# A change to a kernel

A Trainium2 kernel in raw Bass. Each change is traced through the code before it is run; then its result is given, and at the end why.

## The inputs

From the reference program:

~~~python
D_MODEL = 1024
BATCH = 1
SEQ = 128
DEPTH = 1
DEC_BATCH = 1
DEC_SEQ = 1024
PAST_LEN = 128
GRID_W = 64
MLA_HEADS = 8
QK_NOPE = 64
QK_ROPE = 32
V_DIM = 64
Q_LORA = 384
KV_LORA = 256
ROPE_BASE = 10000.0
Q_BLOCK = 128
HG_HEADS = 4
HG_DK = 128
HG_DV = 128
HG_WIDTH = HG_HEADS * HG_DV
HG_CHUNK = 16
D_FF = 2816
CONV_W = 3
EPS = 1e-6
IN_SPLITS = [Q_LORA, KV_LORA, QK_ROPE,
             HG_HEADS * HG_DK,
             HG_HEADS * HG_DK,
             HG_HEADS * HG_DK,
             HG_WIDTH,
             HG_WIDTH,
             D_MODEL,
             D_MODEL]
D_IN = sum(IN_SPLITS)
kernel_name = 'mla_hgrn2_convglu_prefix_diffusion_step'
_drawn_inputs = setup_inputs
def setup_inputs(seed: int = 0) -> dict:
    key = jax.random.key(seed)
    ks = iter(jax.random.split(key, 40))
    def nrm(shape, scale):
        return jax.random.normal(next(ks), shape, jnp.float32) * scale
    def gain(shape):
        return 1.0 + nrm(shape, 0.02)
    D = D_MODEL
    return {
        'x_prompt': nrm((BATCH, SEQ, D), 1.0),
        'x_sample': nrm((DEC_BATCH, DEC_SEQ, D), 1.0),
        'cache_ckv': nrm((DEC_BATCH, DEPTH, PAST_LEN, KV_LORA), 1.0),
        'cache_krope': nrm((DEC_BATCH, DEPTH, PAST_LEN, QK_ROPE), 1.0),
        'state_hgrn_fwd': nrm((DEC_BATCH, DEPTH, HG_HEADS, HG_DK, HG_DV), 0.3),
        'state_hgrn_bwd': nrm((DEC_BATCH, DEPTH, HG_HEADS, HG_DK, HG_DV), 0.3),
        'c': nrm((DEC_BATCH, D), 1.0),
        'c_ctx': nrm((D,), 1.0),
        'w_mod': nrm((DEPTH, D, 6 * D), D ** -0.5),
        'b_mod': nrm((DEPTH, 6 * D), 0.01),
        'g_mix': gain((DEPTH, D)),
        'w_in': nrm((DEPTH, D, D_IN), D ** -0.5),
        'g_q': gain((DEPTH, Q_LORA)),
        'w_uq': nrm((DEPTH, Q_LORA, MLA_HEADS * (QK_NOPE + QK_ROPE)), Q_LORA ** -0.5),
        'g_kv': gain((DEPTH, KV_LORA)),
        'w_ukv': nrm((DEPTH, KV_LORA, MLA_HEADS * (QK_NOPE + V_DIM)), KV_LORA ** -0.5),
        'w_mla_o': nrm((DEPTH, MLA_HEADS * V_DIM, D), (MLA_HEADS * V_DIM) ** -0.5),
        'lb_param': nrm((DEPTH + 1, 2, HG_HEADS * HG_DK), 0.5),
        'g_hg': gain((DEPTH, HG_WIDTH)),
        'w_hg_o': nrm((DEPTH, HG_WIDTH, D), HG_WIDTH ** -0.5),
        'w_out': nrm((DEPTH, D, D), D ** -0.5),
        'g_ffn': gain((DEPTH, D)),
        'w_ffn_in': nrm((DEPTH, D, 2 * D_FF), D ** -0.5),
        'conv_w': nrm((DEPTH, CONV_W, D_FF), CONV_W ** -0.5),
        'conv_b': nrm((DEPTH, D_FF), 0.01),
        'w_ffn_out': nrm((DEPTH, D_FF, D), D_FF ** -0.5),
        'g_final': gain((D,)),
    }
def setup_inputs(seed=0):
    import zlib
    import numpy as np
    out = dict(_drawn_inputs(seed))
    spreads = {}
    factors = {'cache_ckv': 8.0,
     'cache_krope': 8.0,
     'state_hgrn_fwd': 49.656,
     'state_hgrn_bwd': 49.599,
     'b_mod': 3.693,
     'g_mix': 3.286,
     'g_q': 8.0,
     'g_kv': 8.585,
     'g_hg': 8.0,
     'g_ffn': 4.082,
     'conv_b': 36.405,
     'g_final': 7.73}
    for name, (base, spread) in spreads.items():
        noise = np.random.default_rng([zlib.crc32(name.encode()), seed]).standard_normal(out[name].shape)
        drawn = base * np.exp(spread * noise) if base else spread * noise
        out[name] = jnp.asarray(drawn.astype(out[name].dtype))
    for name, factor in factors.items():
        out[name] = (out[name] * factor).astype(out[name].dtype)
    return out
~~~

## The kernel

This version passes the check below. Parts that the changes do not touch are left out, as marked.

~~~python
import numpy as np
import concourse.bass as bass
from concourse import mybir
from contextlib import ExitStack
F32 = mybir.dt.float32
F32R = mybir.dt.float32r
I32 = mybir.dt.int32
ACT = mybir.ActivationFunctionType
ALU = mybir.AluOpType
AX = mybir.AxisListType
P = 128
D = 1024
KD = D // P
TL, TC = 1024, 128
NT = TL + TC
TILES = NT // P
CH, NCH = 384, 3
# ... lines 18 to 37 left out
    at, out = 0, {}
# ... lines 39 to 44 left out
class Arena:
    def __init__(self, nc, offset):
        self.nc, self.at = nc, offset
    def __call__(self, name, shape, dtype=F32):
        size = int(np.prod(shape[1:])) * 4
        t = self.nc.alloc_sbuf_tensor_at(name, list(shape), dtype, offset=self.at)
        self.at += (size + 31) // 32 * 32
        return t
class Signals:
    def __init__(self, nc, ctx, prefix):
        self.nc, self.prefix, self.all = nc, prefix, []
        ctx.callback(self.clear)
    def __call__(self, name):
        self.all.append(self.nc.alloc_semaphore(f"{self.prefix}_{name}"))
        return self.all[-1]
    def clear(self):
        self.nc.clear_and_free_semaphores(self.all)
# ... lines 62 to 64 left out
class WeightStream:
    def __init__(self, nc, arena, sems, tag):
        self.nc = nc
        self.raw = [arena(f"{tag}_w_raw{s}", [P, KD, P]) for s in range(2)]
        self.hi = [arena(f"{tag}_w_hi{s}", [P, KD, P], F32R) for s in range(2)]
        self.lo = [arena(f"{tag}_w_lo{s}", [P, KD, P], F32R) for s in range(2)]
        self.loaded = [sems(f"w_loaded{s}") for s in range(2)]
        self.hi_ready = sems("w_hi_ready")
        self.lo_ready = sems("w_lo_ready")
        self.used = sems("w_used")
    def load(self, sp, c, s, pairs, free=True):
# ... lines 76 to 90 left out
def gemm_chunk(pe, psum, w_hi, w_lo, x_hi, x_lo, kts, before=None):
# ... lines 92 to 103 left out
class Norm:
    def __init__(self, arena, sems, tag, cst, kts, width, rb=None):
        self.cst, self.kts, self.width = cst, kts, width
        self.sq = [arena(f"{tag}_sq{i}", [P, NT]) for i in range(2)]
        self.acc = arena(f"{tag}_acc", [P, NT])
        self.stat = arena(f"{tag}_stat", [P, CH])
        self.rb = arena(f"{tag}_rb", [P, NT]) if rb is None else rb
        self.sq_ready = sems(f"{tag}_sq_ready")
        self.acc_ready = sems(f"{tag}_acc_ready")
        self.sums_ready = sems(f"{tag}_sums_ready")
        self.std_ready = sems(f"{tag}_std_ready")
        self.rstd_ready = sems(f"{tag}_rstd_ready")
        self.rbp_ready = sems(f"{tag}_rbp_ready")
        self.rb_ready = sems(f"{tag}_rb_ready")
# ... lines 118 to 147 left out
    def act_broadcast(self, act, psum3):
        act.wait_ge(self.rbp_ready, 1)
        act.activation(tok3(self.rb[:, :]), psum3[:, 0:NCH, 0:CH], ACT.Copy).then_inc(self.rb_ready, 1)
class Constants:
    def __init__(self, arena):
        self.ident = arena("ident", [P, P])
        self.ones = arena("ones", [P, P])
        self.eps = arena("eps", [P, 8])
        self.cols_a = arena("cols_a", [P, NA])
        self.cols_b = arena("cols_b", [P, NB])
        self.mod = arena("mod", [P, 48, 2])
        self.gain_mix = arena("gain_mix", [P, KD, 2])
        self.gain_ffn = arena("gain_ffn", [P, KD, 2])
        self.lb = arena("lb", [P, 8])
        self.lb1 = arena("lb1", [P, 8])
# ... lines 163 to 172 left out
class LowRank:
    def __init__(self, nc, offset):
        keep = Arena(nc, offset)
        self.q_at = offset
        self.qn_hi, self.qn_lo = keep("qn_hi", [P, 3, NT], F32R), keep("qn_lo", [P, 3, NT], F32R)
        self.c_hi, self.c_lo = keep("ckv_hi", [P, 2, NK], F32R), keep("ckv_lo", [P, 2, NK], F32R)
        self.k_at = keep.at
        self.k_hi = [keep(f"k_hi{e}", [P, NK], F32R) for e in range(2)]
        self.k_lo = [keep(f"k_lo{e}", [P, NK], F32R) for e in range(2)]
        self.rope = keep("rope", [P, NT])
        self.end = keep.at
        self.pqkv = keep("pqkv", [P, 5, NT])
        self.rb_q = Arena(nc, keep.at)("rb_q", [P, NT])
        self.pkr, self.key = keep("pkr", [P, NT]), keep("key", [P, NK])
        self.out_ckv, self.out_kr = keep("out_ckv", [P, KVL]), keep("out_kr", [P, ROPE])
        self.sig_at = keep.at
H_STREAMS = (("f", 1), ("b", 2), ("v", 3), ("q", 0), ("o", 4))
GATE_CHUNKS = 2 * KD
LOW_CHUNKS = (("kv", 0), ("kv", 1), ("kr", 0), ("pq", 0), ("pq", 1), ("pq", 2))
def chunk_order():
    heads = [[(kind, h) for kind, _ in H_STREAMS] for h in range(HH)]
    gates = [("g", n) for n in range(GATE_CHUNKS)]
# ... lines 195 to 198 left out
CHUNKS = chunk_order()
TOTAL = len(CHUNKS)
SLOTS = NCH * TOTAL
# ... lines 202 to 206 left out
def slot_kind(s):
    return CHUNKS[s // NCH][0]
# ... lines 209 to 212 left out
        if slot_kind(s) in ("q", "o", "g"):
# ... lines 214 to 220 left out
SIG_RING = 3
SIG_USE = sigmoid_uses()
# ... lines 223 to 225 left out
        if slot_kind(s) in BY_DVE_KINDS:
# ... lines 227 to 236 left out
    at = {s: [] for s in range(SLOTS)}
# ... lines 238 to 281 left out
def sibling_view(t, first, n, b):
    base = t[:, 0, first:first + n]
    return bass.AP(base.tensor, base.offset, [base.ap[0], [2 * b, n // (2 * b)], [NT + b, 2], [1, b]])
def halves(t, plane, g, b):
    v = t[:, plane, g * CH:(g + 1) * CH].rearrange("p (n h b) -> p n h b", h=2, b=b)
    return v[:, :, 0, :], v[:, :, 1, :]
def block_totals(t, plane, g, b):
    n = CH // (2 * b)
# ... lines 290 to 293 left out
QK = KD // QUARTERS
TAKEN_BY_ACT = (5, 11, 17)
# ... lines 296 to 302 stand in the diff
        first = Arena(nc, base)
        x_rows = [first(f"x_rows{t}", [P, D]) for t in range(TILES)]
        assert first.at <= base + KD * NT * 4
        first = Arena(nc, base + KD * NT * 4)
# ... lines 307 to 310 left out
        assert first.at <= base + 2 * KD * NT * 4
        first = Arena(nc, upper)
# ... lines 313 to 337 left out
        orow = Arena(nc, rows_at)("ostat", [P, CH])
        lbt = early("lbt", [P, 24])
        assert early.at <= low.sig_at - 2 * NT * 4 - KD * 32 * 4
        over = Arena(nc, early_end)
        w_mod = [over(f"s2_w_mod{i}", [P, KD, 512]) for i in range(2)]
        w2_hi = Arena(nc, early_end - NT * 4)("w_chunk2_hi", [P, KD, P], F32R)
        w2_lo = over("w_chunk2_lo", [P, KD, P], F32R)
        assert first_end <= over.at - KD * P * 4 and over.at <= w_mod_end
        k_tok = Arena(nc, early_end)("k_tok", [P, 2, TILES, P])
        osq = kd
        sigt = [Arena(nc, low.sig_at + i * CH * 4)(f"sig{i}", [P, CH]) for i in range(SIG_RING)]
        pqkv, pkr, key, rope = low.pqkv, low.pkr, low.key, low.rope
        norm_kv = Norm(Arena(nc, low.q_at), sems, "nkv", cst, 2, KVL)
        norm_q = Norm(Arena(nc, low.q_at), sems, "nq", cst, 3, QL, low.rb_q)
        small = Arena(nc, low.q_at + 5 * NT * 4)
        ckv_rows, kr_rows = small("ckv_rows", [P, KVL]), small("kr_rows", [P, 96])
        ckv_t = small("ckv_t", [P, 2, PAST])
# ... lines 355 to 361 stand in the diff
        cc_clear, silu_ready, cc_ready, lb_exp, lb_step = sems("cc_clear"), sems("silu_ready"), sems("cc_ready"), sems("lb_exp"), sems("lb_step")
        x_loaded, sq_done, x_std, x_rstd = [sems(f"x_loaded{t}") for t in range(TILES)], sems("x_sq"), sems("x_std"), sems("x_rstd")
        xs_ready, xt_ps = sems("x_scaling_ready"), sems("x_transposed")
# ... lines 365 to 367 left out
        h_y, h_hi_ready, h_lo_ready = sems("h_y"), sems("h_hi_ready"), sems("h_lo_ready")
# ... lines 369 to 422 left out
        with nc.Block() as block:
            @block.sync
            def _(sp):
                def load(c):
                    s = c % 2
                    if CHUNKS[c][0] == "kr":
# ... lines 429 to 436 left out
                                 .rearrange("(k p) n -> p k n", p=P)).then_inc(wm_loaded[n % 2], 16)
                def store_gate(s):
# ... lines 439 to 444 stand in the diff
                def item(kind, h):
                    if kind == "L" and h == 0:
# ... lines 447 to 462 left out
                    if kind == "up_load":
                        sp.wait_ge(q_split_done, 1)
                        sp.wait_ge(ckv_out_t, 1)
                        sp.dma_start(up.raw[:, :, :], io["w_ukv"].rearrange("(k p) n -> p k n", p=P)).then_inc(up_loaded, 16)
# ... lines 467 to 484 left out
                for s in range(SLOTS):
# ... lines 486 to 494 left out
                    if s > 0 and slot_kind(s - 1) == "g":
# ... lines 496 to 505 left out
                    if s == LOW_FIRST + 16:
                        sp.wait_ge(outs, 1)
                        sp.dma_start(io["new_krope"], out_kr[:, :]).then_inc(stored, 16)
# ... lines 509 to 516 stand in the diff
                sp.wait_ge(stored, 32)
            @block.tensor
            def _(pe):
                def product(s, k, n):
                    c, j = divmod(s, NCH)
                    wx, hx = ((0, h_hi), (0, h_lo), (1, h_hi))[n]
                    return pe.matmul(slot_bank(s), weights(c)[wx][:, k, :], hx[:, k, j * CH:(j + 1) * CH],
# ... lines 524 to 528 left out
                def x_tile(t):
                    pe.wait_ge(xs_ready, t + 1)
# ... lines 531 to 564 left out
                def first_chunks(k):
                    if k == 0:
                        x_t_done(pe)
                    pe.wait_ge(h_lo_ready, k + 1)
# ... lines 569 to 606 left out
                def item(kind, h, lv):
# ... lines 608 to 611 left out
                    if kind == "T":
# ... lines 613 to 616 left out
                        pe.wait_ge(by_act, FREED[NCH * CHUNKS.index(("v", h)) + NCH - 1][1])
# ... lines 618 to 623 left out
                    if kind == "L":
                        for g in range(3):
                            n = 3 * lv + g
                            if lv == 0:
                                if g == 0:
                                    pe.wait_ge(kd_ready, h + 1)
                                    pe.wait_ge(f_step, 3 * h + 3)
                                    pe.wait_ge(by_dve, FREED[NCH * CHUNKS.index(("q", h)) + NCH - 1][1])
# ... lines 632 to 767 left out
            def _(act):
# ... lines 769 to 783 left out
                def evict(s):
# ... lines 785 to 799 left out
                    else:
                        u, before, stores = SIG_USE[s]
                        if before is not None:
                            if slot_kind(before) == "g":
                                act.wait_ge(g_stored[u % SIG_RING], 16 * (stores - (kind == "g")))
# ... lines 805 to 946 left out
            def _(pool):
                def item(kind, h, lv):
# ... lines 949 to 953 left out
                    if kind == "K":
# ... lines 955 to 965 left out
                        for g in range(3):
# ... lines 967 to 969 left out
                            lower, _ = halves(kk, 0, g, b)
                            _, of_upper = block_totals(tot[lv - 1], 0, g, b)
                            pool.tensor_tensor(lower, lower, of_upper, ALU.mult)
                            _, upper = halves(kk, 1, g, b)
                            of_lower, _ = block_totals(tot[lv - 1], 1, g, b)
# ... lines 975 to 1011 left out
            def _(dve):
                def evict(s):
# ... lines 1014 to 1016 left out
                    if kind == "q":
                        u, _, _ = SIG_USE[s]
# ... lines 1019 to 1022 left out
                    elif kind == "o":
                        u, _, _ = SIG_USE[s]
# ... lines 1025 to 1040 left out
                def item(kind, h, lv):
# ... lines 1042 to 1062 left out
                    if kind == "L":
# ... lines 1064 to 1068 left out
                        for g in range(3):
# ... lines 1070 to 1080 left out
                            lower, _ = halves(qd, 0, g, b)
                            _, of_upper = block_totals(tot[lv - 1], 1, g, b)
                            dve.tensor_tensor(lower, lower, of_upper, ALU.mult)
                            _, upper = halves(qd, 1, g, b)
                            of_lower, _ = block_totals(tot[lv - 1], 0, g, b)
# ... lines 1086 to 1110 left out
                    if kind == "O":
                        for g in range(3):
                            cols = slice(g * CH, (g + 1) * CH)
                            dve.wait_ge(osq_ready, 3 * h + g + 1)
                            if g == 0:
                                dve.wait_ge(by_dve, FREED[NCH * CHUNKS.index(("o", h)) + NCH - 1][1])
# ... lines 1117 to 1180 left out
                def x_scale(t):
# ... lines 1182 to 1186 left out
                    dve.tensor_scalar(scaling[t % 3][:, :], cst.ident[:, :], rstat[:, 2, t:t + 1], None, ALU.mult).then_inc(xs_ready, 1)
# ... lines 1188 to 1209 left out
                def affine(k):
                    if k >= 2:
                        dve.wait_ge(h_lo_ready, k - 1)
# ... lines 1213 to 1216 left out
                def split_h(k):
                    dve.wait_ge(h_hi_ready, k + 1)
                    dve.tensor_tensor(h_lo[:, k, :], y[k % 2][:, :], h_hi[:, k, :], ALU.subtract).then_inc(h_lo_ready, 1)
# ... lines 1220 to 1291 left out
class HeadTops:
    def __init__(self, sems, low, cst, q_hi, tops, maxima, mx_hi, mx_lo, banks, order):
        self.low, self.cst, self.banks = low, cst, banks
        self.q_hi, self.tops, self.maxima, self.mx_hi, self.mx_lo = q_hi, tops, maxima, mx_hi, mx_lo
        self.order = order
        self.at = {item: n for n, item in enumerate(order)}
        self.full, self.taken = sems("tops_full"), sems("tops_taken")
        self.max_step, self.mx_hi_ready, self.mx_lo_ready = sems("max_step"), sems("mx_hi_ready"), sems("mx_lo_ready")
    def pe(self, pe, h, kind, u):
# ... lines 1301 to 1303 left out
        ps, low, q = self.banks[n % 2], self.low, self.q_hi[h % 2]
# ... lines 1305 to 1348 left out
class UpWeights:
    def __init__(self, nc, offset):
        arena = Arena(nc, offset)
        self.raw = arena("ukv_raw", [P, 2, D])
        self.k_hi, self.k_lo = arena("uk_hi", [P, 2, 512], F32R), arena("uk_lo", [P, 2, 512], F32R)
        self.v_hi, self.v_lo = arena("uv_hi", [P, 2, 512], F32R), arena("uv_lo", [P, 2, 512], F32R)
        self.end = arena.at
# ... lines 1356 to 1365 left out
class MergeHome:
    def __init__(self, nc, below, upper, end):
        kb = KD // 2
        late = Arena(nc, below)
        self.y = [late(f"merge_y{i}", [P, NT]) for i in range(2)]
        self.den = [late(f"o_den{i}", [P, NT]) for i in range(2)]
        self.wo_raw = [late("wo_raw_m0", [P, D])]
        self.den9, self.rden9 = late("den9_last", [P, TILES]), late("rden9_last", [P, TILES])
        assert late.at <= upper
        here = Arena(nc, upper)
        self.rows = [here(f"o_rows{i}", [P, NT]) for i in range(2)]
        self.w_raw = [here(f"s6_w_raw{s}", [P, kb, P]) for s in range(2)]
        self.w_hi = [here(f"s6_w_hi{s}", [P, kb, P], F32R) for s in range(2)]
        self.w_lo = [here(f"s6_w_lo{s}", [P, kb, P], F32R) for s in range(2)]
        self.gates = [here(f"merge_gates{i}", [P, NT]) for i in range(2)]
        self.ready_end = here.at
        mla_hi, mla_lo = here("mla_hi", [P, kb, NT], F32R), here("mla_lo", [P, kb, NT], F32R)
        self.wo_raw.append(here("wo_raw_m1", [P, D]))
        assert here.at <= end
        last = Arena(nc, end)
        self.x_hi = [last("hg_hi", [P, kb, NT], F32R), mla_hi]
        self.x_lo = [last("hg_lo", [P, kb, NT], F32R), mla_lo]
        assert last.at <= HIGH
        top = Arena(nc, HIGH - 32 - kb * 2 * D * 4)
        self.wo_hi = [top(f"wo_hi{k}", [P, D], F32R) for k in range(kb)]
        self.wo_lo = [top(f"wo_lo{k}", [P, D], F32R) for k in range(kb)]
        self.top = HIGH - 32 - kb * 2 * D * 4
def stage_attention(nc, io, cst, sems, psum, lower, more, low, up, home):
    sems.prefix = "s4"
    X_HEAD = 3
    x_loaded, x_hi_ready, x_lo_ready = [sems(f"x_loaded{i}") for i in range(2)], sems("x_hi_ready"), sems("x_lo_ready")
    w_loaded, w_hi_ready, w_lo_ready, g_loaded = sems("w_loaded"), sems("w_hi_ready"), sems("w_lo_ready"), sems("g_loaded")
    assert home.ready_end <= low.k_at
    vst_hi = [more(f"vst_hi{i}", [P, 512], F32R) for i in range(3)]
    vst_lo = [more(f"vst_lo{i}", [P, 512], F32R) for i in range(3)]
    v_uses = [len(range(i, 10, V_RING)) for i in range(V_RING)]
    q_at = lower.at
    q_hi = [lower(f"q_hi{e}", [P, NT], F32R) for e in range(2)]
    q_lo = [lower(f"q_lo{e}", [P, NT], F32R) for e in range(2)]
    qf = lower("qf", [P, NT])
    v_hi, v_lo = [None, None], [None, None]
    v_hi[0], v_lo[0] = lower("v_hi0", [P, 10, P], F32R), lower("v_lo0", [P, 10, P], F32R)
    tops, maxima = lower("att_tops", [P, 8, 3]), lower("att_maxima", [P, TILES])
    mx_hi, mx_lo = lower("mx_hi", [P, P], F32R), lower("mx_lo", [P, P], F32R)
    den9, rden9 = [lower(f"den9_{i}", [P, TILES]) for i in range(2)], [lower(f"rden9_{i}", [P, TILES]) for i in range(2)]
# ... lines 1411 to 1433 left out
    top = HeadTops(sems, low, cst, q_hi, tops, maxima, mx_hi, mx_lo, ps_m, tops_order)
# ... lines 1435 to 1460 left out
    def walk(unit, item):
# ... lines 1462 to 1480 left out
        for h in range(HEADS):
            for kind, u in HEAD_ITEMS:
# ... lines 1483 to 1496 left out
                        item("S", u - 10, h + 1)
                else:
                    item(kind, u, h)
    def sync(sp):
        sp.dma_start(uq_raw[:, :, :], io["w_uq"].rearrange("(k p) n -> p k n", p=P)).then_inc(uq_loaded, 16)
        def unit(kind, x, u):
            n = B_AT[kind, x, u]
            if kind == "k" and u == 2:
                sp.wait_ge(u_dve, n + 1)
# ... lines 1506 to 1512 left out
        def load_k(h):
# ... lines 1514 to 1517 left out
            for dst, name in ((low.k_hi, "k_hi"), (low.k_lo, "k_lo")):
# ... lines 1519 to 1566 left out
        def load_merge(k):
            if k == 0:
                sp.wait_ge(u_full, len(B_UNITS))
            if k < KD // 2:
                if k >= 2:
                    sp.wait_ge(x_lo_ready, k - 1)
                sp.dma_start(home.rows[k % 2][:, :], io["o_hg"][k * P:(k + 1) * P, :]).then_inc(x_loaded[k % 2], 16)
                return
            w = io["w_hg_o"].rearrange("(k p) n -> p k n", p=P)
            for c in range(2):
                sp.dma_start(home.w_raw[c][:, :, :], w[:, :, c * P:(c + 1) * P]).then_inc(w_loaded, 16)
            for c in range(2):
                sp.dma_start(home.gates[c][:, :], io["gates"][(KD + c) * P:(KD + c + 1) * P, :]).then_inc(g_loaded, 16)
        def store(h):
            sp.wait_ge(o_read, 2 * h + 2)
            sp.dma_start(io["o_mla"][h * P:(h + 1) * P, :], o_raw[h % 2][:, :]).then_inc(o_stored[h % 2], 16)
        walk(unit, item)
    def tensor(pe):
# ... lines 1585 to 1608 left out
        def item(kind, u, h):
# ... lines 1610 to 1617 left out
            if kind == "S":
# ... lines 1619 to 1627 left out
                parts = ((low.k_hi, q_hi), (low.k_hi, q_lo), (low.k_lo, q_hi))
# ... lines 1629 to 1638 left out
            if kind == "V":
# ... lines 1640 to 1654 left out
                parts = ((v_hi, p_hi), (v_hi, p_lo), (v_lo, p_hi))
# ... lines 1656 to 1665 left out
    def scalar(act):
# ... lines 1667 to 1709 left out
        def item(kind, u, h):
# ... lines 1711 to 1744 left out
            if kind == "X" and u < KD // 2:
# ... lines 1746 to 1749 left out
                act.activation(home.x_hi[0][:, u, :], home.rows[u % 2][:, :], ACT.Copy).then_inc(x_hi_ready, 1)
            if kind == "X" and u == KD // 2:
                act.wait_ge(w_loaded, 32)
                for c in range(2):
                    act.activation(home.w_hi[c][:, :, :], home.w_raw[c][:, :, :], ACT.Copy).then_inc(w_hi_ready, 1)
# ... lines 1755 to 1861 left out
def stage_merge(nc, io, cst, sems, psum, home, m_hi, m_lo, partial, att):
    sems.prefix = "s6"
    KB = KD // 2
    x_hi, x_lo, w_raw, w_hi, w_lo = home.x_hi, home.x_lo, home.w_raw, home.w_hi, home.w_lo
    rows, den, gates, y = home.rows, home.den, home.gates, home.y
    wo_loaded, wo_hi_ready, wo_lo_ready = [sems(f"wo_loaded{i}") for i in range(2)], sems("wo_hi_ready"), sems("wo_lo_ready")
    psum = [psum[:, 4 * i:4 * i + 4, :] for i in range(2)]
# ... lines 1869 to 1877 left out
    def sync(sp):
# ... lines 1879 to 1885 left out
        def load_gate(c):
# ... lines 1887 to 1889 left out
            sp.dma_start(gates[c % 2][:, :], io["gates"][at:at + P, :]).then_inc(g_loaded[c % 2], 16)
# ... lines 1891 to 1901 left out
        def load_wo(k):
            if k >= 2:
                sp.wait_ge(wo_lo_ready, k - 1)
            sp.dma_start(home.wo_raw[k % 2][:, :], io["w_out"][k * P:(k + 1) * P, :]).then_inc(wo_loaded[k % 2], 16)
# ... lines 1906 to 1911 left out
        at = (HEADS - 1) * P
        sp.dma_start(home.den9[:, :], io["o_mla"][at:at + 1, :].rearrange("o (p n) -> (o p) n", n=TILES)).then_inc(last_loaded, 16)
# ... lines 1914 to 1929 left out
    def scalar(act):
# ... lines 1931 to 1937 left out
        def split_wo(k):
            act.wait_ge(wo_loaded[k % 2], 16 * (k // 2 + 1))
            act.wait_ge(bank_ps, 3 * KD)
            act.activation(home.wo_hi[k][:, :], home.wo_raw[k % 2][:, :], ACT.Copy).then_inc(wo_hi_ready, 1)
# ... lines 1942 to 1991 left out
    def vector(dve):
# ... lines 1993 to 1999 left out
        def split_wo(k):
            dve.wait_ge(wo_hi_ready, k + 1)
            dve.tensor_tensor(home.wo_lo[k][:, :], home.wo_raw[k % 2][:, :], home.wo_hi[k][:, :], ALU.subtract).then_inc(wo_lo_ready, 1)
        def gate_chunk(c):
# ... lines 2004 to 2008 left out
            for j in range(NCH):
# ... lines 2010 to 2012 left out
                dve.tensor_tensor(dst, psum[c % 2][:, j, 0:CH], gates[c % 2][:, cols], ALU.mult).then_inc(gated, 1)
# ... lines 2014 to 2016 left out
        dve.wait_ge(att["gates"], 32)
        dve.wait_ge(last_loaded, 16)
        dve.reciprocal(home.rden9[:, :], home.den9[:, :]).then_inc(last_inverse, 1)
# ... lines 2020 to 2029 left out
PAIRS = DFF // P // 2
GEMMS = 2 * PAIRS
X_RING = 3
# ... lines 2033 to 2038 left out
HT = P // 2
SENT = TILES - 2
PART_TILES = ((0, 5), (5, TILES))
ORDER = (1, 2, 6, 3, 7, 4, 5)
# ... lines 2043 to 2057 left out
    return max(count_of(i, q, b, ORDER) for b in range(2))
# ... lines 2059 to 2061 left out
def stage_out_ffn(nc, io, cst, sems, psum, base, m_hi, m_lo, h_hi, h_lo, home, merge):
    sems.prefix = "s8"
# ... lines 2064 to 2073 left out
    xs_at = first.at
# ... lines 2075 to 2093 left out
    def extra(arena, n, lo):
        (extra_lo if lo else extra_hi)[n] = arena(f"extra_{'lo' if lo else 'hi'}{n}", [P, TILES, KB2, HT], F32R)
    here = Arena(nc, after_h)
# ... lines 2097 to 2102 left out
    slot6_at = here.at
    slot(here, 6)
# ... lines 2105 to 2112 stand in the diff
    slot(here, 7)
    assert here.at <= y_at
    here = Arena(nc, y_at)
    raw1_at = here.at
    raw.append(here("ffn_raw1", [P, 2, KD, P]))
    assert here.at <= gt1_at
# ... lines 2119 to 2121 left out
    assert here.at <= raw0_at
    here = Arena(nc, e_at)
    conv = [here(f"conv{i}", [P, NT]) for i in range(2)]
    s_raw[7] = here("s_raw7", [P, KB2, P])
    here = Arena(nc, home.top)
# ... lines 2127 to 2132 left out
    here = Arena(nc, base)
# ... lines 2134 to 2140 left out
    for i, at in enumerate((raw0_at, raw1_at)):
# ... lines 2142 to 2146 left out
    for i, at in enumerate((slot6_at, slot4_at)):
# ... lines 2148 to 2150 left out
    here = Arena(nc, home.top)
# ... lines 2152 to 2155 left out
    here = Arena(nc, slot1_at + 2 * D * 4)
# ... lines 2157 to 2159 left out
    here = Arena(nc, after_h)
    x1_back = [here(f"x1_back{i}", [P, HALF]) for i in range(4)]
    assert here.at <= slot1_at
    here = Arena(nc, back_at)
    x1_back += [here(f"x1_back{i}", [P, HALF]) for i in range(4, 6)]
    assert here.at <= slot6_at
    here = Arena(nc, x1_at)
    x2 = [here(f"x2_{i}", [P, D]) for i in range(3)]
    assert here.at <= slot7_at
    here = Arena(nc, e_at)
# ... lines 2170 to 2187 left out
    x_loaded, x1_stored = [sems(f"x_loaded{i}") for i in range(X_RING)], [sems(f"x1_stored{i}") for i in range(X_RING)]
    o_ps, o_gated, o_added = sems("out_product"), sems("out_gated"), sems("out_added")
    o_half = sems("out_weights_free")
    sq_done, std_done, rstd_done, xs_ready = sems("sq_done"), sems("std_done"), sems("rstd_done"), sems("xs_ready")
    t_ps, y_ready, h_hi_ready, h_lo_ready = sems("transposed"), sems("y_ready"), sems("h_hi_ready"), sems("h_lo_ready")
# ... lines 2193 to 2195 left out
    x_ready = {(n, b): sems(f"extra_loaded{n}_{b}") for n in range(3) for b in range(2)}
# ... lines 2197 to 2224 left out
    def wait_source(engine, i, q):
        if q in (1, 2, 4):
            engine.wait_ge(raw_loaded[i % 2], 32 * (i // 2 + 1))
        else:
            engine.wait_ge(s_ready, 5 * i + 2 + S_ORDER.index(q))
    def operand(k, q, lo, b):
        a, z = PART_TILES[b]
        if q in (6, 7, 4):
            t = (extra_lo if lo else extra_hi)[(6, 7, 4).index(q)]
            return t[:, a:z, k, :]
        x, half = {1: (0, 0), 2: (1, 0), 3: (1, 1), 5: (0, 1)}[q]
        t = h_lo if lo else h_hi
        return t[:, KB2 * x + k, :].rearrange("p (t h s) -> p t h s", h=2, s=HT)[:, a:z, half, :]
    def sync(sp):
        def load_wo(k):
            n = k - WO_HERE
            if n >= WO_RING:
                sp.wait_ge(wo_lo_ready, n - WO_RING + 1)
# ... lines 2243 to 2253 stand in the diff
            sp.wait_ge(e_lo_ready, t + 1)
            for n, src in enumerate((e_hi, e_lo)):
                sp.dma_start(io["extra"][n * 3 * P:(n + 1) * 3 * P, t * KB2 * HT:(t + 1) * KB2 * HT].rearrange("(o p) n -> p o n", p=P),
                             src[t % 2][:, :, :, :].rearrange("p o k s -> p o (k s)").bitcast(F32)).then_inc(e_stored[t % 2], 16)
        def load_extra(n, b, lo):
# ... lines 2259 to 2261 left out
            sp.dma_start(dst[n][:, a:z, :, :].rearrange("p t k s -> p (t k s)").bitcast(F32),
                         io["extra"][row:row + P, a * KB2 * HT:z * KB2 * HT]).then_inc(x_ready[n, b], 16)
# ... lines 2264 to 2268 left out
        def load_step(j):
            p, k = divmod(j, KO)
            s = raw_slot(j)
            if j < 2:
                sp.wait_ge(w_lo_ready, 7 * (GEMMS - 1 + j))
            elif j < 4:
                sp.wait_ge(product, 14 * GEMMS)
# ... lines 2276 to 2306 left out
        for t in range(TILES - 1):
            sp.wait_ge(o_added, t + 1)
            sp.dma_start(io["x1"][t * P:(t + 1) * P, :], x1[t % X_RING][:, :]).then_inc(x1_stored[t % X_RING], 16)
            if t + X_RING < TILES:
                sp.wait_ge(x1_stored[t % X_RING], 16 * (t // X_RING + 1))
                sp.wait_ge(xs_ready, t + 1)
# ... lines 2313 to 2328 left out
        sp.dma_start(io["x1"][t * P:(t + 1) * P, :], x1[t % X_RING][:, :]).then_inc(x1_stored[t % X_RING], 16)
        sp.wait_ge(e_stored[(SENT - 1) % 2], 32 * ((SENT - 1) // 2 + 1))
# ... lines 2331 to 2338 stand in the diff
            if i % 2 == 0 and i >= 2:
                store_u(i // 2 - 1)
# ... lines 2341 to 2360 left out
    def split_weight(act, i, q):
        wait_source(act, i, q)
        if i == 0:
            if q in (1, 2):
                act.wait_ge(wo_lo_ready, KD - WO_HERE)
            elif q == 6:
                act.wait_ge(o_half, 1)
            elif q == 3:
                act.wait_ge(o_ps, O_UNITS)
            elif q == 7:
                act.wait_ge(t_ps, 2 * (TILES - 1))
            else:
                act.wait_ge(o_gated, O_UNITS)
        else:
            act.wait_ge(product, product_count(i - 1, q))
        act.activation(w_hi[q][:, :, :], weight_source(i, q), ACT.Copy).then_inc(w_hi_ready, 1)
    def scalar(act):
# ... lines 2378 to 2385 left out
        def square_rows(t):
            act.wait_ge(o_added, t + 1)
            act.activation(xs[t % 2][:, :], x1[t % X_RING][:, :], ACT.Square, accum_out=stat[:, 0, t:t + 1]).then_inc(sq_done, 1)
        def affine(t):
            g = group(t)
            act.wait_ge(t_ps, 2 * t + 2)
            if t >= 2:
                act.wait_ge(h_lo_ready, t - 1)
# ... lines 2394 to 2398 left out
        def h_split(t):
            act.wait_ge(t_ready, t + 1)
            act.activation(h_hi[:, :, t * P:(t + 1) * P], y[t % 2][:, :, :], ACT.Copy).then_inc(h_hi_ready, 1)
# ... lines 2402 to 2410 left out
        def copy(i, b):
            act.wait_ge(product, count_of(i, 1, b, ORDER))
            if i == 0:
                act.wait_ge(xs_ready, TILES - 1)
                act.wait_ge(x1_stored[0], 16 * TILES // X_RING)
            else:
                act.wait_ge(posted, count_of(i - 1, 6, b, POSTED))
            act.activation(p1[:, part_cols(b)], acc(i, 1, b), ACT.Copy).then_inc(copied, 1)
# ... lines 2419 to 2421 left out
        def split_step(j):
# ... lines 2423 to 2425 left out
            if j == 0:
                act.wait_ge(product, product_count(GEMMS - 1, 1))
            elif j == 1:
                act.wait_ge(product, product_count(GEMMS - 1, 3))
# ... lines 2430 to 2432 left out
            if j == 0:
                act.wait_ge(product, product_count(GEMMS - 1, 6))
            elif j == 1:
                act.wait_ge(product, product_count(GEMMS - 1, 4))
# ... lines 2437 to 2559 left out
    def tensor(pe):
# ... lines 2561 to 2568 left out
        def transposes(t):
            pe.wait_ge(xs_ready, t + 1)
            for half in range(2):
# ... lines 2572 to 2576 left out
                last.then_inc(t_ps, 1)
# ... lines 2578 to 2590 left out
        def strassen(i, q, b):
            pe.wait_ge(w_lo_ready, 7 * i + ORDER.index(q) + 1)
            if i == 0:
                pe.wait_ge(h_lo_ready, 5 if b == 0 else TILES)
                if q in (6, 7, 4):
                    pe.wait_ge(x_ready[(6, 7, 4).index(q), b], 32)
# ... lines 2597 to 2620 left out
        def unit_free(p, o):
            n = 6 * p + o
            if n < 8:
                pe.wait_ge(posted, count_of(GEMMS - 1, LAST_USERS[n // 2], n % 2, POSTED))
# ... lines 2625 to 2680 left out
    def vector(dve):
        def residual(t):
            for half in range(2):
# ... lines 2684 to 2687 left out
                if half == 0 and t >= 2:
                    dve.wait_ge(t_ps, 2 * (t - 2) + 2)
# ... lines 2690 to 2692 left out
            dve.wait_ge(x_loaded[t % X_RING], 16 * (t // X_RING + 1))
            dve.tensor_tensor(x1[t % X_RING][:, :], x1[t % X_RING][:, :], xs[t % 2][:, :], ALU.add).then_inc(o_added, 1)
        def normalize(t):
# ... lines 2696 to 2698 left out
            dve.tensor_scalar(xs[t % 2][:, :], x1[t % X_RING][:, :], stat[:, 2, t:t + 1], None, ALU.mult).then_inc(xs_ready, 1)
        def affine(t):
            g = group(t)
            dve.wait_ge(t_ps, 2 * t + 1)
            if t >= 2:
                dve.wait_ge(h_lo_ready, t - 1)
# ... lines 2705 to 2733 left out
        def h_split(t):
            dve.wait_ge(h_hi_ready, t + 1)
            dve.tensor_tensor(h_lo[:, :, t * P:(t + 1) * P], y[t % 2][:, :, :], h_hi[:, :, t * P:(t + 1) * P],
                              ALU.subtract).then_inc(h_lo_ready, 1)
        def split_weight(i, q):
            dve.wait_ge(w_hi_ready, 7 * i + ORDER.index(q) + 1)
            wait_source(dve, i, q)
            dve.tensor_tensor(w_lo[q][:, :, :], weight_source(i, q), w_hi[q][:, :, :], ALU.subtract).then_inc(w_lo_ready, 1)
        def post(i, q, b):
            dve.wait_ge(product, count_of(i, q, b, ORDER))
# ... lines 2744 to 2753 stand in the diff
                    dve.wait_ge(conv_step, 10 * (i // 2) + 5 * x + 5)
                else:
                    dve.wait_ge(u_ready, i - 1 + x)
            if q in (2, 6):
                dve.wait_ge(copied, count_of(i, 1, b, COPIED))
            if q == 2:
                dve.tensor_tensor(rows_of(0, 0, b), tiled(ps_q), tiled(p1[:, cols]), ALU.add).then_inc(posted, 1)
            if q == 6:
                dve.tensor_tensor(u2[:, cols], ps_q, p1[:, cols], ALU.add).then_inc(posted, 1)
            if q in (3, 7):
                dve.wait_ge(posted, count_of(i, 6, b, POSTED))
                dve.tensor_tensor((u4 if q == 3 else u2)[:, cols], ps_q, u2[:, cols], ALU.add).then_inc(posted, 1)
            if q in (4, 5):
                dve.wait_ge(posted, count_of(i, 7, b, POSTED))
                last = dve.tensor_tensor(rows_of(1, int(q == 5), b), tiled(ps_q), tiled(u2[:, cols]), ALU.add)
                if q == 5:
                    last = dve.tensor_tensor(rows_of(0, 1, b), tiled(ps_q), tiled(u4[:, cols]), ALU.add)
                last.then_inc(posted, 1)
# ... lines 2772 to 2790 left out
        def value(g, x):
# ... lines 2792 to 2794 left out
            dve.tensor_tensor(conv[x][:, :], gpad[x][:, :], conv[x][:, :], ALU.mult).then_inc(u_ready, 1)
        def split_step(j):
            s, r = step_slot(j), raw_slot(j)
            dve.wait_ge(w2_hi_ready, j + 1)
            if j == 0:
                dve.wait_ge(product, product_count(GEMMS - 1, 2))
            elif j == 1:
                dve.wait_ge(product, product_count(GEMMS - 1, 7))
# ... lines 2803 to 2854 left out
        split_weight(0, 6)
        extra_low(TILES - 3)
        last = TILES - 1
        residual(last)
        split_weight(0, 3)
# ... lines 2860 to 2868 stand in the diff
        h_split(last)
        extra_low(last - 1)
        extra_low(last)
        post(0, 3, 0)
        post(0, 7, 0)
        for i in range(GEMMS):
# ... lines 2875 to 2878 left out
                value(g - 1, 0)
                value(g - 1, 1)
# ... lines 2881 to 2892 stand in the diff
            split_step(j)
            first = (j // KO - 1) * PASS_TILES
# ... lines 2895 to 2897 left out
            if j > KO and j % KO in SQUARE_AT:
                end_add(first + SQUARE_AT.index(j % KO))
            if j > KO and j % KO - 1 in SQUARE_AT:
                end_scale(first + SQUARE_AT.index(j % KO - 1))
# ... lines 2902 to 2904 left out
            if t > TILES - PASS_TILES:
                end_scale(t - 1)
# ... lines 2907 to 2912 stand in the diff
    base = persistent.at
    half = 2 * KD * NT * 4
    upper = base + half + 6 * KD * P * 4
    low = LowRank(nc, upper)
    up = UpWeights(nc, low.end)
# ... lines 2918 to 2924 stand in the diff
    m_hi, m_lo = mix("m_hi", [P, KD, NT], F32R), mix("m_lo", [P, KD, NT], F32R)
    partial = Arena(nc, base + half // 2)("merge_partial", [P, KD, NT])
    again = Arena(nc, base)
# ... lines 2928 to 2933 stand in the diff
        (merge_sync, merge_tensor, merge_scalar, merge_vector, merge_gpsimd), merge_links = stage_merge(nc, io, cst, sems, psum, home, m_hi, m_lo, partial, att_links)
        out_sync, out_tensor, out_scalar, out_vector, out_gpsimd = stage_out_ffn(nc, io, cst, sems, psum, base, m_hi, m_lo, h2_hi, h2_lo, home, merge_links)
# ... lines 2936 to 2941 stand in the diff
            @block.tensor
            def _(pe):
                att_tensor(pe)
# ... lines 2945 to 2947 left out
            def _(act):
                att_scalar(act)
# ... lines 2950 to 2952 left out
            def _(dve):
                att_vector(dve)
# ... lines 2955 to 2957 left out
            def _(pool):
# ... lines 2959 to 3009 left out
    io = {}
    for name, a in arrays.items():
        io[name] = nc.dram_tensor(f"in_{name}", a.shape, mybir.dt.from_np(a.dtype), kind="ExternalInput").ap()
    for name, shape in OUTPUTS:
        flat = (int(np.prod(shape[:-1])), shape[-1])
        io[name] = nc.dram_tensor(f"out_{name}", flat, F32, kind="ExternalOutput").ap()
    for name, rows, cols in (("gates", GATE_CHUNKS * P, NT), ("o_mla", HEADS * P, NT), ("o_hg", HH * DK, NT),
                             ("x1", NT, D), ("rows", 4, D), ("extra", 6 * P, TILES * (KD // 2) * (P // 2)), ("u", DFF, NT), ("q", HEADS * QH, NT), ("mx", 2 * HEADS, NT), ("rden", HEADS, NT)):
        io[name] = nc.dram_tensor(f"scratch_{name}", (rows, cols), F32, kind=SCRATCH).ap()
    for name, rows, cols in (("k_hi", HEADS * VD, NK), ("k_lo", HEADS * VD, NK), ("v_hi", HEADS * P, 10 * VD), ("v_lo", HEADS * P, 10 * VD)):
        io[name] = nc.dram_tensor(f"scratch_{name}", (rows, cols), F32, kind=SCRATCH).ap()
# ... lines 3021 to 3031 left out
~~~

## The check

Each version is built for the chip and then run in the instruction-level simulator with its race detector on. The run must end, and the outputs must be finite and agree with the reference within bounds. A version can fail by a data race, a semaphore race, a deadlock, NaN or inf, wrong values, a read of memory that it has not written, or a refusal by the build. The simulator fills memory that was never written with NaN and refuses most reads of bytes that still belong to an earlier tile.

## Change 1, to the kernel above

~~~diff
--- before.py
+++ after.py
@@ -296,7 +296,7 @@
 def takes(n):
     act = sum(x <= n for x in TAKEN_BY_ACT)
     return ("act", act) if n in TAKEN_BY_ACT else ("dve", n + 1 - act)
-def stage_project(nc, io, cst, base, upper, h_hi, h_lo, low, up):
+def stage_project(nc, io, cst, base, upper, h_hi, h_lo, low, up, g_stored):
     with ExitStack() as ctx:
         sems = Signals(nc, ctx, "s2")
         w = WeightStream(nc, Arena(nc, base + 2 * KD * NT * 4), sems, "s2")
@@ -355,7 +355,6 @@
         out_ckv, out_kr = low.out_ckv, low.out_kr
         psum = ctx.enter_context(nc.psum_tensor("s2_psum", [P, 8, 512], F32))
         b_ps, by_act, by_dve, sig_done = sems("bank_product"), sems("evicted_act"), sems("evicted_dve"), sems("sigmoid_done")
-        g_stored = [sems(f"gate_stored{i}") for i in range(SIG_RING)]
         rot_ready = sems("rot_ready")
         sel_step, wm_loaded = sems("sel_step"), [sems(f"wm_loaded{i}") for i in range(2)]
         consts_loaded, ones_set, vec_t, vec_cols = sems("consts_loaded"), sems("ones_set"), sems("vec_transposed"), sems("vec_columns")
@@ -439,6 +438,8 @@
                     _, n = CHUNKS[s // NCH]
                     u, _, _ = SIG_USE[s]
                     j = s % NCH
+                    if s == SLOTS - 1:
+                        return
                     sp.wait_ge(sig_done, u + 1)
                     sp.dma_start(io["gates"][n * P:(n + 1) * P, j * CH:(j + 1) * CH],
                                  sigt[u % SIG_RING][:, :]).then_inc(g_stored[u % SIG_RING], 16)
@@ -509,8 +510,6 @@
                         sp.wait_ge(outs, 2)
                         sp.dma_start(io["new_ckv"], out_ckv[:, :]).then_inc(stored, 16)
                 store_gate(SLOTS - 1)
-                for i in range(SIG_RING):
-                    sp.wait_ge(g_stored[i], 16 * sum(slot_kind(s) == "g" and SIG_USE[s][0] % SIG_RING == i for s in SIG_USE))
                 sp.wait_ge(ctx_stored, 32 * HH)
                 sp.wait_ge(o_stored, 16 * HH)
                 sp.wait_ge(rows_out, 64)
@@ -2105,8 +2104,12 @@
     s_raw[5] = here("s_raw5", [P, KB2, P])
     assert here.at <= x1_at
     here = Arena(nc, x1_at)
-    p1, u2, u4 = [here(name, [P, TILES * HT]) for name in ("ffn_p1", "ffn_u2", "ffn_u4")]
-    gpad = [here(f"ffn_rows{i}", [P, NT]) for i in range(2)]
+    p1 = here("ffn_p1", [P, TILES * HT])
+    gpad = [here("ffn_rows0", [P, NT])]
+    u4 = here("ffn_u4", [P, TILES * HT])
+    gpad.append(here("ffn_rows1", [P, NT]))
+    assert here.at >= xs_at
+    u2 = here("ffn_u2", [P, TILES * HT])
     assert here.at <= xs_at + D * 4
     here = Arena(nc, xs_at + D * 4)
     slot7_at = here.at
@@ -2243,11 +2246,11 @@
             sp.dma_start(wo_raw[n % WO_RING][:, :], io["w_out"][k * P:(k + 1) * P, :]).then_inc(wo_loaded[n % WO_RING], 16)
         def load_x(t):
             sp.dma_start(x1[t % X_RING][:, :], io["x"](t)).then_inc(x_loaded[t % X_RING], 16)
-        def load_raw(i):
+        def load_raw(i, parts=(0, 1)):
             g, value = divmod(i, 2)
             if i >= 2:
                 sp.wait_ge(w_lo_ready, 7 * (i - 1))
-            for x in range(2):
+            for x in parts:
                 at = (DFF if value else 0) + (2 * g + x) * P
                 sp.dma_start(raw[i % 2][:, x, :, :], win[:, :, at:at + P]).then_inc(raw_loaded[i % 2], 16)
         def store_e(t):
@@ -2331,8 +2334,10 @@
         for n in range(3):
             for lo in range(2):
                 load_extra(n, 1, lo)
+        sp.wait_ge(h_lo_ready, TILES - 1)
+        load_raw(1, (1,))
         sp.wait_ge(h_lo_ready, TILES)
-        load_raw(1)
+        load_raw(1, (0,))
         for i in range(GEMMS):
             if 2 <= i + 1 < GEMMS:
                 load_raw(i + 1)
@@ -2744,10 +2749,14 @@
             cols = part_cols(b)
             ps_q = acc(i, q, b)
             if i == 0 and b == 0 and q == 2:
+                dve.wait_ge(xs_ready, TILES - 1)
+                for x in (0, 1):
+                    dve.wait_ge(x1_stored[x], 16 * TILES // X_RING)
+            if i == 0 and b == 0 and q == 6:
+                dve.wait_ge(t_ps, 2 * TILES)
+            if i == 0 and b == 0 and q == 3:
                 dve.wait_ge(xs_ready, TILES)
-                for x in (1, 2):
-                    dve.wait_ge(x1_stored[x], 16 * TILES // X_RING)
-                dve.wait_ge(t_ps, 2 * TILES)
+                dve.wait_ge(x1_stored[2], 16 * TILES // X_RING)
             if i > 0 and q in (2, 4):
                 x = int(q == 4)
                 if i % 2:
@@ -2860,9 +2869,9 @@
         normalize(last)
         split_weight(0, 7)
         split_weight(0, 4)
+        post(0, 2, 0)
         affine(last)
         h_split(last - 1)
-        post(0, 2, 0)
         combine_last()
         post(0, 6, 0)
         split_weight(0, 5)
@@ -2881,12 +2890,17 @@
             for q, b in events(i):
                 if q in POSTED and (i, b) != (0, 0) or (i, b) == (0, 0) and q in (4, 5):
                     post(i, q, b)
-                if b == 1 and i % 2 and q == 1:
+                if b == 1 and i % 2 and q == 2:
                     conv_gate(g, 1)
-                if b == 1 and i + 1 < GEMMS:
+                if b == 1 and 1 < i + 1 < GEMMS:
                     split_weight(i + 1, q)
+                if b == 1 and i == 0 and q in ORDER[2:]:
+                    split_weight(1, ORDER[ORDER.index(q) - 2])
                 if b == 1 and i == GEMMS - 1 and q in (3, 4):
                     split_step((3, 4).index(q))
+            if i == 0:
+                for q in ORDER[-2:]:
+                    split_weight(1, q)
         value(PAIRS - 1, 0)
         value(PAIRS - 1, 1)
         for j in range(2, STEPS):
@@ -2907,6 +2921,20 @@
         end_scale(TILES - 1)
     return sync, tensor, scalar, vector, gpsimd
 LOW, HIGH = 16512, 229376
+class LastGate:
+    def __init__(self, nc, io, sig_at, g_stored):
+        self.io, self.g_stored = io, g_stored
+        self.sig = [Arena(nc, sig_at + i * CH * 4)(f"sig_again{i}", [P, CH]) for i in range(SIG_RING)]
+    def store(self, sp):
+        s = SLOTS - 1
+        _, n = CHUNKS[s // NCH]
+        u, _, _ = SIG_USE[s]
+        j = s % NCH
+        sp.dma_start(self.io["gates"][n * P:(n + 1) * P, j * CH:(j + 1) * CH],
+                     self.sig[u % SIG_RING][:, :]).then_inc(self.g_stored[u % SIG_RING], 16)
+    def wait(self, sp):
+        for i in range(SIG_RING):
+            sp.wait_ge(self.g_stored[i], 16 * sum(slot_kind(s) == "g" and SIG_USE[s][0] % SIG_RING == i for s in SIG_USE))
 def program(nc, io):
     persistent = Arena(nc, LOW)
     cst = Constants(persistent)
@@ -2918,7 +2946,9 @@
     assert low.sig_at + SIG_RING * CH * 4 <= HIGH and up.end <= low.sig_at
     arena = Arena(nc, base)
     h_hi, h_lo = arena("h_hi", [P, KD, NT], F32R), arena("h_lo", [P, KD, NT], F32R)
-    stage_project(nc, io, cst, base, upper, h_hi, h_lo, low, up)
+    g_stored = [nc.alloc_semaphore(f"gate_stored{i}") for i in range(SIG_RING)]
+    stage_project(nc, io, cst, base, upper, h_hi, h_lo, low, up, g_stored)
+    last_gate = LastGate(nc, io, low.sig_at, g_stored)
     lower, more = Arena(nc, base), Arena(nc, up.end)
     home = MergeHome(nc, base + half, upper, low.end)
     mix = Arena(nc, base)
@@ -2928,6 +2958,7 @@
     h2_hi, h2_lo = again("h2_hi", [P, KD, NT], F32R), again("h2_lo", [P, KD, NT], F32R)
     with ExitStack() as ctx:
         sems = Signals(nc, ctx, "s4")
+        sems.all += g_stored
         psum = ctx.enter_context(nc.psum_tensor("late_psum", [P, 8, 512], F32))
         (att_sync, att_tensor, att_scalar, att_vector, att_gpsimd), att_links = stage_attention(nc, io, cst, sems, psum, lower, more, low, up, home)
         assert lower.at <= upper and more.at <= HIGH
@@ -2936,6 +2967,8 @@
         with nc.Block() as block:
             @block.sync
             def _(sp):
+                last_gate.store(sp)
+                last_gate.wait(sp)
                 att_sync(sp)
                 merge_sync(sp)
                 out_sync(sp)
~~~

### Trace

1. Hunks in order.
 - `stage_project` takes `g_stored`. Its own allocation goes.
 - `store_gate` returns at `s == SLOTS - 1`, and the closing `g_stored` waits go.
 - The FFN overlay at `x1_at` is reordered to p1, gpad0, u4, gpad1, u2.
 - `load_raw` gains `parts`, and raw[1] part 1 loads at `h_lo_ready` 8, part 0 at 9.
 - `post` for i=0, b=0 has its waits split over q=2, 6, 3.
 - `post(0, 2, 0)` moves ahead of `affine(last)`.
 - `conv_gate(g, 1)` moves from q=1 to q=2.
 - `split_weight(1, ·)` lags by two events.
 - `LastGate` stores the last gate piece and waits for all gate stores on SP ahead of `att_sync`. `g_stored` is cleared with s4.

2. Last gate, ordering of the write. Uses are q 12, o 12, g 48, so 72 in all. The last use is u=71, ring 71 % 3 = 2. The skipped `sp.wait_ge(sig_done, u + 1)` ordered ACT's write with the DMA. The DMA now sits in the next `nc.Block()`. The second block already reads `low` and `up` tiles that stage 2 produced, with the stage 2 semaphores cleared between, so the join of the blocks is what orders such data. The same join covers the last `sig_done` increment against its clear.

3. Does `sig_again2` read written bytes? It lies at `low.sig_at + 2*CH*4`, exactly where `sigt[2]` lies, and ACT wrote those 384 columns. The name differs but address, shape and dtype agree, and these are fixed-address tensors with no slot handed over. The bytes are written.

4. Semaphore totals. 48 gate slots give one store each. Stage 2 issues 47 and `LastGate.store` one. `LastGate.wait` asks 16 times the g uses per ring index, the full total. Within a ring, ACT's `g_stored` wait before refilling separates successive stores. The semaphores are not in the s2 list, so nothing clears them in flight, and `sems.all += g_stored` clears them after s4. That hunk counts correctly.

5. Who overwrites the ring in attention? In bytes from `low.end`: `up.end` = 8192 + 4*4096 = 24576. `sig_at` = 23040 + 4608 + 5120 + 1024 + 128 = 33920, which is 9344 above `more`'s start. The vst tiles are 6 * 2048 = 12288: vst_lo1 at 8192..10240, vst_lo2 at 10240..12288. sig0 is 9344..10880, sig1 10880..12416, sig2 12416..13952. So vst_lo1 and vst_lo2 overlap sig0 and sig1, and later `more` tiles may reach sig2. Stores of u=69, 70 may still be in flight at the block's end, since their wait was removed from stage 2.

6. What orders those vst writes after the DMA reads? SP runs `last_gate.wait(sp)` and only then `att_sync`, whose first act is the uq load incrementing `uq_loaded`. Any engine that waits for `uq_loaded` before its first vst write is ordered behind all gate stores. Those waits and the order of `B_UNITS` are in left-out lines (1220 to 1291, 1411 to 1709 and 1755 to 1861). The hazard stays open: a v unit that wrote vst_lo1 or vst_lo2 before the uq split would race. The placement of the wait ahead of the uq load closes it only through that dependency.

7. Gate readers. `load_merge` reads `io["gates"]` from the same SP stream, after `last_gate.wait`. That DRAM read is ordered.

8. Overlay bytes from `x1_at`: p1 0..2304, gpad0 ..6912, u4 ..9216, gpad1 ..13824, u2 ..16128. With x1 slots of 4096 and xs[0] at 12288, the assertions hold: 13824 >= 12288 and 16128 <= 16384. p1 lies in x1[0]. gpad0 is in x1[0], x1[1]. u4 is in x1[1], x1[2]. gpad1 is in x1[2], xs[0]. u2 is in xs[0].

9. Post waits against those. q=2 writes gpad0: `xs_ready` 8 covers normalize through tile 7, and x1_stored[0], [1] >= 48 covers tiles 6 and 7. q=6 writes u2 in xs[0]: tile 8 uses xs[8 % 2 = 0], read by the transposes, and `t_ps` 18 closes it. q=3 writes u4: x1_stored[2] >= 48 covers tile 8, and `xs_ready` 9 its read. gpad1 is written at q=4, 5, later on DVE. ACT's p1 copy keeps x1_stored[0]. All places are covered.

10. Moving `post(0, 2, 0)`. It needs product of (0,2,0), which wants `h_lo_ready` 5 and two w_lo splits, and `copied` 1. ACT's `copy(0, 0)` wants `xs_ready` 8 and x1_stored[0] 48, both reachable since `normalize(last)` already ran. If ACT placed that copy behind `h_split(last)`, which waits `t_ready` 9 and so DVE's `affine(last)`, a cycle would form. ACT's order is left out. Its wait is for TILES - 1, not TILES, which suits a copy ahead of the last tile.

11. raw[1]. Two y tiles of 4096 bytes and two raw parts of 4096 match if y[0] comes first. Tile 7 uses y[1], part 1. DVE's h_split(7) reads it and raises `h_lo_ready` to 8. Tile 8 uses y[0], part 0, freed at 9. Both DMAs still total 32 on raw_loaded[1], so `wait_source` is met only by both. A tile 7 combine after h_split(7) would matter, but only `combine_last()` is printed there.

12. `split_weight(1, ·)`. Triggers at q=6,3,7,4,5 split 1,2,6,3,7, then the tail splits 4,5. That is ORDER, seven increments, so `w_lo_ready` 7+idx+1 keeps its meaning. No post of i=0 needs an i=1 product, so the delay closes no cycle. The guard `1 < i + 1` prevents doubles.

13. `conv_gate(g, 1)`. For odd i, q=2 waits `conv_step` 10*(i//2)+5 from x=0, and q=4 waits +10 from x=1. ORDER puts q=2 before q=4, so the gate still runs before its rows are overwritten, if events(i) keeps that order. DVE now does split_weight(i+1, 1) before the gate. Should ACT wait on that gate before its hi split of q=1, both would stop. The ACT lines are left out.

14. Weighing. No printed line shows a fault. The riskiest new access is the DMA read of the sigmoid ring running into attention against the vst tiles, closed by `last_gate.wait(sp)` ahead of the uq load if the engines depend on `uq_loaded` first. Next are the two possible ACT–DVE cycles. The forecast is a pass, with a race as the leading alternative.

Verdict before the run: it passes the check (chance of passing: 64 in 100).

### Result

The version read memory that it had not written, or went out of bounds.

~~~text
RuntimeError: Attempt to read data for sbuf tensor sig_again2_8450 (id: 120) accessed memory that's potentially conflicting with
  - sig2_148 (line 50, 
~~~

## Trying a fix

The message, cut after "(line 50,", says that a read through `sig_again2_8450` met bytes recorded for `sig2_148`. ACT fills the sigmoid ring through `sigt`, whose tensors are `sig0` to `sig2`. The last gate use is u = 71, and 71 % 3 = 2, so ACT writes `sig2`. `LastGate.__init__` allocates a second tensor `sig_again2` at `low.sig_at + 2 * CH * 4`, and nothing writes through it before `last_gate.store(sp)` reads it. Step 3 takes equal address, shape and dtype as enough; the simulator keeps the bytes with the tensor that wrote them. The `self.sig` line set it off. The DMA must read through the tensor ACT wrote. Publishing `sigt` on `low` supplies that without moving an allocation. No other printed line of the change reads through a second name.

~~~diff
--- before.py
+++ after.py
@@ -347,4 +347,5 @@
         osq = kd
         sigt = [Arena(nc, low.sig_at + i * CH * 4)(f"sig{i}", [P, CH]) for i in range(SIG_RING)]
+        low.sig = sigt
         pqkv, pkr, key, rope = low.pqkv, low.pkr, low.key, low.rope
         norm_kv = Norm(Arena(nc, low.q_at), sems, "nkv", cst, 2, KVL)
@@ -2925,5 +2926,5 @@
     def __init__(self, nc, io, sig_at, g_stored):
         self.io, self.g_stored = io, g_stored
-        self.sig = [Arena(nc, sig_at + i * CH * 4)(f"sig_again{i}", [P, CH]) for i in range(SIG_RING)]
+        self.sig = sig_at
     def store(self, sp):
         s = SLOTS - 1
@@ -2949,5 +2950,5 @@
     g_stored = [nc.alloc_semaphore(f"gate_stored{i}") for i in range(SIG_RING)]
     stage_project(nc, io, cst, base, upper, h_hi, h_lo, low, up, g_stored)
-    last_gate = LastGate(nc, io, low.sig_at, g_stored)
+    last_gate = LastGate(nc, io, low.sig, g_stored)
     lower, more = Arena(nc, base), Arena(nc, up.end)
     home = MergeHome(nc, base + half, upper, low.end)
~~~

The last store now reads `sig2` itself, so writer and reader share one tensor. Addresses, the 48 stores and the semaphore totals stay the same, and three allocations disappear. The first fault stopped the run at the start of the second block, so it may hide a race between the ring reads and the vst tiles, or a fault in the reordered feed-forward part. The waits traced there hold in the printed lines, so a pass is likelier than not. Chance of passing: 77 in 100.

The patched version passed the check.

The run confirms that reading through the tensor ACT wrote ends the refusal, and shows no second fault, though the patched version was not run on a chip. The patch only quiets the check: addresses, bytes, waits and counts stay as they were, and nothing of the change is given up. The forecast's "hold in the printed lines" is too strong: the vst waits and ACT's order are in left-out lines. No reordered hunk was tested alone.

## Why change 1 failed

The deciding rule is the stated check, "refuses most reads of bytes that still belong to an earlier tile". Equal address, shape and dtype do not carry ownership over. The original kernel was protected because `store_gate` read `sigt` itself.

Both names resolve to the same SBUF bytes, so on a chip the DMA would fetch the sigmoid values that ACT wrote. Only the checker objects (not run on a chip).

The trace in hindsight. Step 3 went wrong. It noted that the "name differs but address, shape and dtype agree" and closed with "The bytes are written." That assumes ownership follows the address, whereas the printed check names the tile as owner. Listing the writers of `sig_again2` gives none.

Step 6 tied the safety of the vst writes to `uq_loaded` coming after `last_gate.wait(sp)`. The patched version changes no wait and passed with the race detector on, so no race showed there; which wait protects the writes stays in left-out lines. The same pass shows that neither of the two ACT–DVE cycles formed.

Step 14 said that no printed line shows a fault, which is false: the `sig_again{i}` allocation and its read in `store` are both printed. The recounts of 72 uses, 48 gate stores, 9344 bytes and the overlay offsets hold.

To carry over. When a change reads through a newly allocated tensor at an old address, check that the last write of those bytes was made through that same tensor; matching offset, shape and dtype do not satisfy this simulator's ownership check, which refuses most reads of bytes that still belong to an earlier tile.
